# A change to a kernel

A Trainium2 kernel in Tile. Each change is traced through the code before it is run; then its result is given, and at the end why.

## The inputs

From the reference program:

~~~python
D_MODEL = 1024
BATCH = 1
SEQ = 128
DEPTH = 2
DEC_BATCH = 1
DEC_SEQ = 512
PAST_LEN = 128
GRID_W = 64
EPS = 1e-6
N_HEADS = 8
N_KV_HEADS = 2
Q_PER_KV = N_HEADS // N_KV_HEADS
HEAD_DIM = 128
ATTN_Q = N_HEADS * HEAD_DIM
ATTN_KV = N_KV_HEADS * HEAD_DIM
ROPE_THETA = 10000.0
Q_BLOCK = 128
CONV_WIDTH = 512
CONV_K = 3
DN_HEADS = 4
DN_DK = 128
DN_DV = 128
DN_QK = DN_HEADS * DN_DK
DN_VW = DN_HEADS * DN_DV
DN_CONV_K = 3
DN_CHUNK = 64
D_FF = (((8 * D_MODEL + 2) // 3 + 255) // 256) * 256
IN_SIZES = (CONV_WIDTH, CONV_WIDTH, CONV_WIDTH,
            ATTN_Q, ATTN_KV, ATTN_KV,
            DN_QK, DN_QK, DN_VW, DN_VW, 2 * DN_HEADS, 2 * DN_HEADS,
            3 * D_MODEL)
D_IN = sum(IN_SIZES)
SPLIT_IDX = tuple(int(s) for s in np.cumsum(IN_SIZES)[:-1])
kernel_name = 'hybrid_diffusion_trunk_step'
_drawn_inputs = setup_inputs
def setup_inputs(seed: int = 0) -> dict:
    key = jax.random.key(seed)
    ks = jax.random.split(key, 32)
    f32 = jnp.float32
    D = D_MODEL
    def nrm(k, shape, scale):
        return jax.random.normal(k, shape, f32) * scale
    def gain(k, shape):
        return 1.0 + 0.05 * jax.random.normal(k, shape, f32)
    dt = jnp.exp(jax.random.uniform(ks[20], (DEPTH, 2, DN_HEADS), f32, math.log(1e-3), math.log(1e-1)))
    return {
        'x_prompt': nrm(ks[0], (BATCH, SEQ, D), 1.0),
        'x_sample': nrm(ks[1], (DEC_BATCH, DEC_SEQ, D), 1.0),
        'cache_k': nrm(ks[2], (DEC_BATCH, DEPTH, PAST_LEN, N_KV_HEADS, HEAD_DIM), 1.0),
        'cache_v': nrm(ks[3], (DEC_BATCH, DEPTH, PAST_LEN, N_KV_HEADS, HEAD_DIM), 1.0),
        'state_dn': nrm(ks[4], (DEC_BATCH, DEPTH, 2, DN_HEADS, DN_DK, DN_DV), 0.1),
        'c': nrm(ks[5], (DEC_BATCH, D), 1.0),
        'c_ctx': nrm(ks[6], (D,), 1.0),
        'w_mod': nrm(ks[7], (DEPTH, D, 6 * D), D ** -0.5),
        'b_mod': nrm(ks[8], (DEPTH, 6 * D), 0.02),
        'g_pre1': gain(ks[9], (DEPTH, D)),
        'g_post1': gain(ks[10], (DEPTH, D)),
        'g_pre2': gain(ks[11], (DEPTH, D)),
        'g_post2': gain(ks[12], (DEPTH, D)),
        'w_in': nrm(ks[13], (DEPTH, D, D_IN), D ** -0.5),
        'conv_w': nrm(ks[14], (DEPTH, CONV_K, CONV_WIDTH), CONV_K ** -0.5),
        'g_qn': gain(ks[15], (DEPTH, HEAD_DIM)),
        'g_kn': gain(ks[16], (DEPTH, HEAD_DIM)),
        'dn_conv_w': nrm(ks[17], (DEPTH, DN_CONV_K, 2 * DN_QK + DN_VW), DN_CONV_K ** -0.5),
        'dn_a_log': jnp.log(jax.random.uniform(ks[18], (DEPTH, 2, DN_HEADS), f32, 1.0, 16.0)),
        'dn_dt_bias': dt + jnp.log(-jnp.expm1(-dt)),
        'dn_norm_g': gain(ks[19], (DEPTH, DN_DV)),
        'w_pa': nrm(ks[21], (DEPTH, CONV_WIDTH, D), CONV_WIDTH ** -0.5),
        'w_pb': nrm(ks[22], (DEPTH, ATTN_Q, D), ATTN_Q ** -0.5),
        'w_pc': nrm(ks[23], (DEPTH, DN_VW, D), DN_VW ** -0.5),
        'w_o': nrm(ks[24], (DEPTH, D, D), D ** -0.5),
        'w_gate': nrm(ks[25], (DEPTH, D, D_FF), D ** -0.5),
        'w_up': nrm(ks[26], (DEPTH, D, D_FF), D ** -0.5),
        'w_down': nrm(ks[27], (DEPTH, D_FF, D), D_FF ** -0.5),
    }
def setup_inputs(seed=0):
    import zlib
    import numpy as np
    out = dict(_drawn_inputs(seed))
    spreads = {}
    factors = {'cache_k': 6.189, 'cache_v': 5.416, 'state_dn': 2.912, 'g_qn': 8.0, 'dn_norm_g': 4.645}
    for name, (base, spread) in spreads.items():
        noise = np.random.default_rng([zlib.crc32(name.encode()), seed]).standard_normal(out[name].shape)
        drawn = base * np.exp(spread * noise) if base else spread * noise
        out[name] = jnp.asarray(drawn.astype(out[name].dtype))
    for name, factor in factors.items():
        out[name] = (out[name] * factor).astype(out[name].dtype)
    return out
~~~

## The kernel

This version passes the check below. Parts that the changes do not touch are left out, as marked.

~~~python
import math
from contextlib import ExitStack
import concourse.bass as bass
import concourse.tile as tile
from concourse import mybir
from concourse._compat import with_exitstack
F32 = mybir.dt.float32
F32R = mybir.dt.float32r
AF = mybir.ActivationFunctionType
ALU = mybir.AluOpType
AX = mybir.AxisListType
P = 128
NT = 640
HF = NT // 2
D = 1024
KD = D // P
DEPTH = 2
DFF = 2816
KF = DFF // P
NH = 8
EPS = 1e-6
SEGS = (((0, 128, 1), (128, 320, 0)), ((320, 640, 0),))
COL = {"cb": 0, "cc": 512, "cx": 1024, "aq": 1536, "ak": 2560, "av": 2816, "dq": 3072, "dk": 3584,
       "dv": 4096, "dz": 4608, "beta": 5120, "a": 5128, "gate": 5136}
NL, NB = 3, 5
NH_, NC_, NF_, NT_ = 16, 24, 16, 4
NWR, NW = 3, 3
NXO, NRR, NVW, NDG = 3, 3, 2, 2
KEEP = ("C", "C", "C", "C", "E", None)
LEAD = ("C", "C", "C", "C", "E")
F1 = 14
NGB = 4
NPD = 2
NLD = 2
PSQ = (0, 0, 0, 0, 0, 0, 2, 2)
NSQ = (0, 0, 0, 0, 0, 0, 0, 1)
ENDG = (3, 7)
Y_QKV, Y_NAT, Y_EL, Y_INV, Y_SCAN, Y_O = 1.127, 4.215, 1.368, 1.962, 2.959, 2.917
Y_AT, Y_AQ, Y_AK, Y_AKK, Y_DO = 0.446, 1.037, 0.438, 2.07, 2.558
MB = 3
PB, PF = 11.0, 11.0
@with_exitstack
def tile_trunk(ctx: ExitStack, tc: tile.TileContext, I: dict, O: list, layers=DEPTH):
    nc = tc.nc
    V, A, T, G, SY = nc.vector, nc.scalar, nc.tensor, nc.gpsimd, nc.sync
    sb = ctx.enter_context(tc.tile_pool(name="sb", bufs=1))
    pp = ctx.enter_context(tc.tile_pool(name="pp", bufs=1, space=bass.MemoryType.PSUM))
    dr = ctx.enter_context(tc.tile_pool(name="dr", bufs=1, space=bass.MemoryType.DRAM))
    def slot(name, shape=(P, NT), dt=F32, tag="F"):
        n = {"H": NH_, "C": NC_, "F": NF_}[tag]
        return sb.tile(list(shape), dt, tag=tag, name=name, bufs=n)
    def cslot(name, shape=(P, NT), dt=F32):
        return slot(name, shape, dt, "C")
    def half(name, tag="T"):
        return sb.tile([P, HF], F32, tag=tag, name=name, bufs={"T": NT_, "acc": 3, "rs": 2, "xo": NXO}[tag])
    def lbank():
        return pp.tile([P, 512], F32, tag="l", name="l", bufs=NL)
    def bank(name):
        return pp.tile([P, 512], F32, tag="c", name=name, bufs=NB)
    def small(name, shape, bufs, dt=F32):
        return sb.tile(list(shape), dt, tag=name, name=name, bufs=bufs)
    def hv(t, h):
        return t[:, h * HF:(h + 1) * HF]
    CG = ((0, 3), (3, 5))
    def chunked(name, mm, ev):
        for c0, c1 in CG:
            b = bank(name).rearrange("p (c n) -> p c n", c=4)
            for c in range(c0, c1):
                mm(b[:, c - c0, :], c)
            ev(b[:, :c1 - c0, :], c0, c1)
    def split(hi, lo, src):
        A.copy(hi, src)
        V.tensor_sub(lo, src, hi.bitcast(F32))
    def drain(g):
        for _ in g or ():
            pass
    A.preload_act_table_set("natural_log_exp_and_others")
    ident = small("ident", (P, P), 1)
    cst = small("cst", (P, 728), 1)
    ones = small("ones", (P, P), 1)
    onesc = small("onesc", (P, 2), 1)
    eps = small("eps", (P, 1), 1)
    lnq = small("lnq", (P, 1), 1)
    rows = {}
    rows2 = slot("rows2", (32, P))
    V.memset(ones, 1.0)
    V.memset(onesc, 1.0)
    V.memset(eps, EPS)
    V.memset(lnq, -0.5 * math.log(P))
    SY.dma_start(out=ident, in_=I["cst"][:, 0:P])
    def vrow(ap):
        return ap.rearrange("(m p) -> m p", p=P)
    def load_rows(l):
        r = rows[l] = slot("rows", (P, P))
        yield SY.dma_start(out=r[0:48], in_=vrow(I["b_mod"][l]))
        for i, nm in enumerate(("g_pre1", "g_post1", "g_pre2", "g_post2")):
            yield SY.dma_start(out=r[48 + 8 * i:56 + 8 * i], in_=vrow(I[nm][l]))
        yield SY.dma_start(out=r[80:92], in_=I["conv_w"][l].rearrange("t (m p) -> (t m) p", p=P))
        yield SY.dma_start(out=r[92:128], in_=I["dn_conv_w"][l].rearrange("t (m p) -> (t m) p", p=P))
    def rstd(dst, src, scale, post=0.0):
        A.activation(dst, src, AF.Ln, scale=scale, bias=eps)
        A.activation(dst, dst, AF.Exp, scale=-0.5, bias=post)
    def ones_rstd(dst, sq, scale, post=0.0):
        for h in range(2):
            b = bank("osum")[:, :HF]
            T.matmul(b, lhsT=ones, rhs=hv(sq, h), start=True, stop=True)
            A.activation(hv(dst, h), b, AF.Ln, scale=scale, bias=eps)
        A.activation(dst, dst, AF.Exp, scale=-0.5, bias=post)
    def sumsq(accs, src, n):
        if not accs:
            accs.append(half("acc", "acc"))
            A.activation(accs[0], src, AF.Square)
            return
        t = half("sqt")
        A.activation(t, src, AF.Square)
        if n == 1:
            accs.append(t)
        else:
            (V if n == 2 else G).tensor_add(accs[0], accs[0], t)
    def half_rstd(accs, name):
        pr = bank(name)[:, :HF]
        for i, acc in enumerate(accs):
            T.matmul(pr, lhsT=ones, rhs=acc, start=(i == 0), stop=(i == len(accs) - 1))
        r = half("rs", "rs")
        rstd(r, pr, 1.0 / D)
        return r
    def prenorm_sum(src, h):
        accs = []
        for k in range(KD):
            sumsq(accs, hv(src[k], h), PSQ[k])
        return accs
    def prenorm_apply(src, h, r, gs, sh, hh, ks=range(KD)):
        for k in ks:
            if k:
                yield
            hi, lo = hh[k]
            t = half("hv")
            if h == 0:
                V.tensor_mul(t, hv(src[k], h), r)
                f = half("hf")
                for c0, c1, s in SEGS[h]:
                    g_, s_ = gs[:, k, s:s + 1], sh[:, k, s:s + 1]
                    if s:
                        V.tensor_scalar(out=f[:, c0:c1], in0=t[:, c0:c1], scalar1=g_, scalar2=s_, op0=ALU.mult, op1=ALU.add)
                    else:
                        A.activation(f[:, c0:c1], t[:, c0:c1], AF.Identity, scale=g_, bias=s_)
                A.copy(hv(hi, h), f)
                V.tensor_sub(hv(lo, h), f, hv(hi, h).bitcast(F32))
                continue
            s = 0
            V.scalar_tensor_tensor(out=t, in0=hv(src[k], h), scalar=gs[:, k, s:s + 1], in1=r, op0=ALU.mult, op1=ALU.mult)
            A.activation(hv(hi, h), t, AF.Identity, bias=sh[:, k, s:s + 1])
            V.scalar_tensor_tensor(out=hv(lo, h), in0=t, scalar=sh[:, k, s:s + 1], in1=hv(hi, h).bitcast(F32),
                                   op0=ALU.add, op1=ALU.subtract)
    def prenorm_half(src, h, gs, sh, hh):
        accs = prenorm_sum(src, h)
        r = half_rstd(accs, "pn")
        yield
        yield from prenorm_apply(src, h, r, gs, sh, hh)
    xs = [cslot(f"x{k}") for k in range(KD)]
    def load_x(c):
        xn = sb.tile([P, D], F32, tag="E", name="xn", bufs=3)
        src = I["x_prompt"][0] if c == 0 else I["x_sample"][0, (c - 1) * P:c * P]
        SY.dma_start(out=xn, in_=src)
        if c == 0:
            SY.dma_start(out=rows2[0:8], in_=vrow(I["c"][0]))
            SY.dma_start(out=rows2[8:16], in_=vrow(I["c_ctx"]))
        for g in range(2):
            pt = bank("xt")
            for j in range(4):
                T.transpose(pt[:, j * P:(j + 1) * P], xn[:, (4 * g + j) * P:(4 * g + j + 1) * P], ident)
            for j in range(4):
                (A.copy if j % 2 else V.tensor_copy)(xs[4 * g + j][:, c * P:(c + 1) * P], pt[:, j * P:(j + 1) * P])
    load_x(0)
    cols2 = small("cols2", (P, 22), 1)
    pt = bank("c2")
    T.transpose(pt[:, :16], rows2[:16, :], ident[:16, :16])
    A.copy(cols2[:, 0:16], pt[:, :16])
    sc = small("sc", (P, 8, 2), 1)
    e = small("sce", (P, 16), 1)
    A.activation(e, cols2[:, 0:16], AF.Exp, scale=-1.0)
    A.activation(e, e, AF.Ln, bias=1.0)
    A.activation(e, e, AF.Exp, scale=-1.0)
    V.tensor_mul(sc, cols2[:, 0:16].rearrange("p (s k) -> p k s", s=2), e.rearrange("p (s k) -> p k s", s=2))
    for c in range(1, 5):
        load_x(c)
    w00 = {}
    def small_loads():
        yield from load_rows(0)
        for i, nm in enumerate(("g_qn", "g_kn", "dn_norm_g")):
            for l in range(DEPTH):
                yield SY.dma_start(out=rows2[16 + 2 * i + l:17 + 2 * i + l], in_=I[nm][l:l + 1])
    def load_first(p, sl=iter(())):
        for k in range(KD):
            for u in (p, p + 2):
                w = w00[u, k] = slot("wm0", (P, 512), tag="HF"[p])
                SY.dma_start(out=w, in_=I["w_mod"][0, k * P:(k + 1) * P, u * 512:(u + 1) * 512])
                next(sl, None)
    load_first(0, small_loads())
    SY.dma_start(out=cst, in_=I["cst"][:, P:P + 728])
    Ud = (cst[:, 0:P], cst[:, P:2 * P])
    Md = (cst[:, 2 * P:3 * P], cst[:, 3 * P:4 * P])
    MK32 = cst[:, 512:576].rearrange("p (a b) -> p a b", a=2)
    SEL = cst[:, 704:712]
    SELG = cst[:, 712:728]
    MK64 = cst[:, 576:704].rearrange("p (a b) -> p a b", a=2)
    cols = [small(f"cols{i}", (P, P), 1) for i in range(2)]
    def make_cols(l):
        pt = bank("ct")
        T.transpose(pt[:, :P], rows[l], ident)
        A.copy(cols[l], pt[:, :P])
    sums = [prenorm_sum(xs, h) for h in range(2)]
    modst = small("modst", (P, 512), 1)
    G.memset(modst, 0.0)
    modT = [small(f"modT{i}", (P, 48, 2), 1) for i in range(2)]
    gsc = [[small(f"gsc{i}_{n}", (P, 8, 2), 1) for n in range(4)] for i in range(2)]
    def mod_mm(pm, u, k, w):
        T.matmul(pm[32 * u:32 * u + 2, :], lhsT=sc[:, k, :], rhs=w, start=(k == 0), stop=(k == KD - 1))
    def mod_rows(pm, us):
        for u in us:
            (V.tensor_copy if u % 2 else A.copy)(modst[32 * u:32 * u + 2, :], pm[32 * u:32 * u + 2, :])
    def mod_cols(l, t, us):
        pm2 = bank("pm2")
        for b in range(4):
            T.matmul(pm2[:, 8 * b:8 * b + 8], lhsT=modst[:, b * P:(b + 1) * P], rhs=SEL, start=True, stop=True)
        n, us = len(us), slice(us[0], us[-1] + 1, us[1] - us[0])
        V.tensor_tensor(out=modT[l][:, t * 16:t * 16 + 16, :].rearrange("p (u b) s -> p b u s", u=4)[:, :, us, :],
                        in0=pm2[:, 0:32].rearrange("p (b u s) -> p b u s", b=4, u=4)[:, :, us, :],
                        in1=cols[l][:, t * 16:t * 16 + 16].rearrange("p (u b) -> p b u", u=4)[:, :, us].unsqueeze(3)
                        .to_broadcast([P, 4, n, 2]), op=ALU.add)
    def mod_first(p):
        pm = bank("pm")
        for k in range(KD):
            for u in (p, p + 2):
                mod_mm(pm, u, k, w00[u, k])
        if p == 0:
            make_cols(0)
            rr.extend(half_rstd(x, "pn") for x in sums)
            pt = bank("c2")
            T.transpose(pt[:, :22], rows2[:22, :], ident[:22, :22])
            A.copy(cols2[:, 16:22], pt[:, 16:22])
        mod_rows(pm, (p, p + 2))
        mod_cols(0, 0, (p, p + 2))
        ks = slice(4 * p, 4 * p + 4)
        V.scalar_tensor_tensor(out=gsc[0][0][:, ks], in0=modT[0][:, 8 + 4 * p:12 + 4 * p, :], scalar=1.0,
                               in1=cols[0][:, 48 + 4 * p:52 + 4 * p].unsqueeze(2).to_broadcast([P, 4, 2]),
                               op0=ALU.add, op1=ALU.mult)
    def mod_part(l, i):
        pm = None
        n = 0
        for k0 in range(0, KD, MB):
            ws = []
            for k in range(k0, min(k0 + MB, KD)):
                w = sb.tile([P, 1024], F32, tag="E", name="wm", bufs=3)
                SY.dma_start(out=w, in_=I["w_mod"][l, k * P:(k + 1) * P, i * D:(i + 1) * D])
                ws.append((k, w))
            yield
            if pm is None:
                pm = bank("pm")
            for k, w in reversed(ws):
                for u in range(4):
                    T.matmul(pm[32 * u:32 * u + 2, 0:256], lhsT=sc[:, k, :], rhs=w[:, u * 256:(u + 1) * 256],
                             start=(n == 0), stop=(n == KD - 1))
                n += 1
        for u in range(4):
            (V.tensor_copy if u % 2 else A.copy)(modst[32 * u:32 * u + 2, 0:256], pm[32 * u:32 * u + 2, 0:256])
        yield
        pm2 = bank("pm2")
        for b in range(2):
            T.matmul(pm2[:, 8 * b:8 * b + 8], lhsT=modst[:, b * P:(b + 1) * P], rhs=SEL, start=True, stop=True)
        V.tensor_tensor(out=modT[l][:, i * 8:i * 8 + 8, :].rearrange("p (u b) s -> p b u s", u=4),
                        in0=pm2[:, 0:16].rearrange("p (b u s) -> p b u s", b=2, u=4),
                        in1=cols[l][:, i * 8:i * 8 + 8].rearrange("p (u b) -> p b u", u=4).unsqueeze(3)
                        .to_broadcast([P, 2, 4, 2]), op=ALU.add)
        v = modT[l][:, i * 8:i * 8 + 8, :]
        g = {1: (0, 0), 2: (1, 1), 4: (2, 2), 5: (3, 3)}.get(i)
        if g is None:
            return
        gv = cols[l][:, 48 + 8 * g[1]:56 + 8 * g[1]].unsqueeze(2).to_broadcast([P, 8, 2])
        if i in (1, 4):
            V.scalar_tensor_tensor(out=gsc[l][g[0]], in0=v, scalar=1.0, in1=gv, op0=ALU.add, op1=ALU.mult)
        else:
            V.tensor_tensor(out=gsc[l][g[0]], in0=v, in1=gv, op=ALU.mult)
    def wsplit(raw, shape, keep=None):
        if keep:
            hi, lo = slot("wkh", shape, F32R, keep), slot("wkl", shape, F32R, keep)
        else:
            hi = sb.tile(shape, F32R, tag="wh", name="whi", bufs=NW)
            lo = sb.tile(shape, F32R, tag="wl", name="wlo", bufs=NW)
        split(hi, lo, raw)
        return hi, lo
    def wblock(src, nk, keep=None):
        raw = sb.tile([P, nk, P], F32, tag="wr", name="wraw", bufs=NWR)
        SY.dma_start(out=raw, in_=src.rearrange("(k p) f -> p k f", p=P))
        return wsplit(raw, [P, nk, P], keep)
    def mm3(out, wh, wl, ah, al, first, last):
        T.matmul(out, lhsT=wh, rhs=ah, start=first, stop=False)
        T.matmul(out, lhsT=wh, rhs=al, start=False, stop=False)
        T.matmul(out, lhsT=wl, rhs=ah, start=False, stop=last)
    def wblocks(src, nk, keep=None):
        out = []
        k = 0
        if keep == "E":
            hi, lo = [sb.tile([P, 8, P], F32R, tag="E", name="wk", bufs=3) for _ in range(2)]
            for k in range(0, nk, 4):
                raw = sb.tile([P, 4, P], F32, tag="wr", name="wraw", bufs=NWR)
                SY.dma_start(out=raw, in_=src[k * P:(k + 4) * P].rearrange("(k p) f -> p k f", p=P))
                split(hi[:, k:k + 4], lo[:, k:k + 4], raw)
            return [(hi, lo, nk)]
        while k < nk:
            n = min(4, nk - k)
            hi, lo = wblock(src[k * P:(k + n) * P], n, keep)
            out.append((hi, lo, n))
            k += n
        return out
    def lin_half(blocks, acts, h, ev):
        pb = lbank()[:, :HF]
        i = 0
        for hi, lo, nk in blocks:
            for j in range(nk):
                ah, al = acts[i]
                mm3(pb, hi[:, j, :], lo[:, j, :], hv(ah, h), hv(al, h), i == 0, i == len(acts) - 1)
                i += 1
        ev(h, pb)
    def linear(src, acts, ev):
        bl = wblocks(src, len(acts))
        for h in range(2):
            lin_half(bl, acts, h, ev)
    def group(items, side=None):
        bl = [b if callable(b) or isinstance(b, list) else wblocks(b, len(a), k) for b, a, _, k in items]
        for h in range(2):
            for b, (_, a, ev, _) in zip(bl, items):
                if callable(b):
                    b(h)
                else:
                    lin_half(b, a, h, ev)
                if h == 0:
                    next(side or iter(()), None)
            drain(side)
    def sig_ev(dst, keep=None, halves=False):
        def ev(h, pb):
            A.activation(hv(dst, h), pb, AF.Exp, scale=-1.0)
            if keep is not None:
                V.tensor_copy(hv(keep, h), pb)
            if halves:
                sig_tail(hv(dst, h))
            elif h:
                sig_tail(dst)
        return ev
    def sig_tail(dst):
        A.activation(dst, dst, AF.Ln, bias=1.0)
        A.activation(dst, dst, AF.Exp, scale=-1.0)
    def mul_ev(dst, src):
        def ev(h, pb):
            V.tensor_mul(hv(dst, h), hv(src, h), pb)
        return ev
    def copy_ev(dst):
        def ev(h, pb):
            A.copy(hv(dst, h), pb)
        return ev
    def hslots(name, tag):
        return [(slot(f"{name}h{k}", dt=F32R, tag=tag), slot(f"{name}l{k}", dt=F32R, tag=tag)) for k in range(KD)]
    xd = dr.tile([KD, P, NT], F32, name="xd")
    def store_x(src):
        for k in range(KD):
            SY.dma_start(out=xd[k], in_=src[k])
    def lin_res(srcw, acts, ys, gs, keeps, part, after, end=False):
        accs = [[], []]
        n0 = KD - len(keeps)
        def ev(m):
            def f(h, pb):
                src = pb
                if part:
                    src = hv(ys[m], h)
                    V.tensor_add(src, src, pb)
                sumsq(accs[h], src, NSQ[m])
                for c0, c1, s in SEGS[h]:
                    A.mul(ys[m][:, c0:c1], src[:, c0 - h * HF:c1 - h * HF], gs[:, m, s:s + 1])
            return f
        def w(m):
            return srcw[:, m * P:(m + 1) * P]
        for m in range(n0):
            linear(w(m), acts, ev(m))
        bl = [wblocks(w(n0 + i), len(acts), k) for i, k in enumerate(keeps)]
        if end:
            xe = [slot("xe", tag="H") for _ in range(KD)]
            for k in range(KD):
                SY.dma_start(out=xe[k], in_=xd[k])
        def norm(h):
            r = half_rstd(accs[h], "ln")
            for k in range(KD):
                if end:
                    xo = hv(xe[k], h)
                else:
                    xo = half("xo", "xo")
                    SY.dma_start(out=xo, in_=hv(xd[k], h))
                E_ = G if end and k in ENDG else V
                E_.tensor_mul(hv(ys[k], h), hv(ys[k], h), r)
                E_.tensor_add(hv(ys[k], h), hv(ys[k], h), xo)
            yield from after(h)
        side = iter(())
        for h in range(2):
            for i, b in enumerate(bl):
                lin_half(b, acts, h, ev(n0 + i))
                next(side, None)
            drain(side)
            side = norm(h)
            next(side, None)
        return side
    mixd = dr.tile([KD, P, NT], F32, name="mixd")
    sgd = dr.tile([3, KD, P, NT], F32, name="sgd")
    def gate(l, b, m, tag="F"):
        c0 = COL["gate"] + b * D + m * P
        sg = slot("sg", tag=tag)
        linear(I["w_in"][l, :, c0:c0 + P], cur["h"], sig_ev(sg))
        return sg
    def gates(l, b, m0=0, m1=KD):
        for m in range(m0, m1):
            SY.dma_start(out=sgd[b, m], in_=gate(l, b, m))
            gated.add((l, b, m))
            yield 6.5
    gated = set()
    def branch(l, b, acts, wname, first=False, res=None, tag="F"):
        for m in range(KD):
            if (l, b, m) in gated:
                sg = slot("sgl", tag=tag)
                SY.dma_start(out=sg, in_=sgd[b, m])
            else:
                sg = gate(l, b, m, tag)
                yield 6.5
            if not first:
                old = slot("mixo", tag=tag)
                SY.dma_start(out=old, in_=mixd[m])
            linear(I[wname][l, :, m * P:(m + 1) * P], acts, mul_ev(sg, sg))
            if not first:
                V.tensor_add(sg, sg, old)
            if res is None:
                SY.dma_start(out=mixd[m], in_=sg)
            else:
                hi, lo = slot(f"mh{m}", dt=F32R), slot(f"ml{m}", dt=F32R)
                split(hi, lo, sg)
                res.append((hi, lo))
            yield 0.8 * len(acts)
    cur = {}
    def padded(kind):
        t = slot(kind, (P, 643), tag="C" if kind == "padc" else "F")
        G.memset(t[:, 0:1], 0.0)
        G.memset(t[:, 129:130], 0.0)
        G.memset(t[:, 642:643], 0.0)
        return t
    def conv3(dst, t, w):
        V.tensor_scalar_mul(dst, t[:, 0:641], w(0))
        V.scalar_tensor_tensor(out=dst, in0=t[:, 1:642], scalar=w(1), in1=dst, op0=ALU.mult, op1=ALU.add)
        V.scalar_tensor_tensor(out=dst, in0=t[:, 2:643], scalar=w(2), in1=dst, op0=ALU.mult, op1=ALU.add)
    PS = (((0, 128, 1), (128, 320, 130)), ((0, 320, 322),))
    def conv_branch(l, ya):
        hh = cur["h"]
        W = I["w_in"][l]
# ... lines 459 to 463 left out
            def ev_x(h, pb):
                for a, b, o in PS[h]:
                    V.tensor_mul(t[:, o:o + b - a], hv(cc, h)[:, a:b], pb[:, a:b])
# ... lines 467 to 471 left out
            def ev_b(h, pb):
                for a, b, o in PS[h]:
                    V.tensor_mul(hv(z, h)[:, a:b], y[:, o - 1:o - 1 + b - a], pb[:, a:b])
# ... lines 475 to 480 left out
    def qk_rope(dst, src, cos, sin):
        sw = cslot("rsw", (P, 512))
        V.stream_shuffle(sw, src, [i ^ 1 for i in range(32)])
        V.tensor_mul(sw, sw, sin)
        V.tensor_mul(dst, src, cos)
        V.tensor_add(dst, dst, sw)
    def attn_kv(l, kv):
        hh = cur["h"]
        W = I["w_in"][l]
        rt = sb.tile([P, 1024], F32, tag="E", name="rope", bufs=3)
# ... lines 491 to 500 left out
        for i in range(4):
            raw = sb.tile([P, 2, 256], F32, tag="wr", name="wraw", bufs=NWR)
# ... lines 503 to 506 left out
        for c in range(5):
            pt = bank("vn")
            for k in range(KD):
                hi, lo = wb[k // 2]
                ah, al = hh[k]
# ... lines 512 to 514 left out
                T.matmul(pt[:, :256], lhsT=ah[:, cs], rhs=wl, start=False, stop=False)
                T.matmul(pt[:, :256], lhsT=al[:, cs], rhs=wh, start=False, stop=(k == KD - 1))
            if c == 0:
                A.copy(nv, pt[:, :256])
# ... lines 519 to 521 left out
        KT, KP = [], []
        for g in range(2):
            sq, kr, kn = cslot("ksq"), cslot("kr"), cslot("kn")
            def ev_k(h, pb):
                A.activation(hv(sq, h), pb, AF.Square)
                A.activation(hv(kn, h), pb, AF.Identity, scale=cols2[:, 18 + l:19 + l])
# ... lines 528 to 548 left out
    def attn_q(l, h, kv, qs):
        hh = cur["h"]
        W = I["w_in"][l]
        c0 = COL["aq"] + h * P
        sq, qg = cslot("qsq"), cslot("qg")
        def ev_q(h_, pb):
            A.activation(hv(sq, h_), pb, AF.Square)
            A.activation(hv(qg, h_), pb, AF.Identity, scale=cols2[:, 16 + l:17 + l])
# ... lines 557 to 570 left out
    def attn_head(l, h, kv, qs):
# ... lines 572 to 574 left out
        of = slot(f"o{h}")
        hd = slice(g * P, (g + 1) * P)
        def soft(c, parts):
# ... lines 578 to 582 left out
            if len(parts) == 2:
                V.scalar_tensor_tensor(out=nb[:, 0:1], in0=nb[:, 0:1], scalar=nb[:, 1:2], in1=rc, op0=ALU.min, op1=ALU.mult)
            else:
                V.tensor_mul(nb[:, 0:1], nb[:, 0:1], rc)
# ... lines 587 to 600 left out
        def a_prompt():
            psc = bank("psc")[:, :P]
            mm3(psc, qh[:, 0:P], ql[:, 0:P], kp[:, 0, :], kp[:, 1, :], True, True)
            return [soft(0, [psc])]
        def b_prompt(sm_):
            p, dg = sm_[0]
            psc = bank("psp")
            T.matmul(psc[:, 0:P], lhsT=p, rhs=dg, start=True, stop=True)
            pth = cslot("pth", (P, 2, P), F32R)
            split(pth[:, 0, :], pth[:, 1, :], psc[:, 0:P])
            mm3(psc[:, P:2 * P], Vh[0][:, 0, hd], Vl[0][:, 0, hd], pth[:, 0, :], pth[:, 1, :], True, True)
            A.copy(of[:, 0:P], psc[:, P:2 * P])
        def a_sample(pr2):
            out = []
            for c in (1 + 2 * pr2, 2 + 2 * pr2):
                cs = slice(c * P, (c + 1) * P)
                parts = []
                for h_ in range(2):
                    b = bank("sco")[:, :HF]
                    mm3(b, qh[:, cs], ql[:, cs], hv(kh, h_), hv(kl, h_), True, True)
                    parts.append(b)
                out.append(soft(c, parts))
            return out
# ... lines 624 to 647 left out
    gd = [dr.tile([2, 5, 8, P], F32, name=f"gd{l}") for l in range(DEPTH)]
    def dn_gates(l):
        raw = slot("wg", (P, KD, 32), tag="C")
        G.memset(raw, 0.0)
        c0 = COL["beta"]
# ... lines 653 to 660 left out
        def lin(h):
            pb = lbank()[:, :HF]
            for i in range(2):
                for a in range(2):
                    for j in range(4):
                        k = 2 * j + i
                        T.matmul(pb[32 * j:32 * j + 32], lhsT=raw[:, k, :], rhs=hv(hh[k][a], h).bitcast(F32),
                                 start=(i + a == 0), stop=(i + a == 2))
            A.copy(hv(lg, h), pb)
            if h:
                gz.extend(dn_gates_tail(l, lg, dtal))
# ... lines 672 to 706 left out
    def dn_qkv(l, which, h):
        c0 = COL[("dq", "dk", "dv")[which]] + h * P
        t = padded("padc")
        def ev(h_, pb):
            for a, b, o in PS[h_]:
                A.copy(t[:, o:o + b - a], pb[:, a:b])
        return (I["w_in"][l, :, c0:c0 + P], cur["h"], ev, None), t
# ... lines 714 to 726 left out
            def later():
                pr = bank("dqr")
                for c in range(5):
                    T.matmul(pr[:, 2 * c:2 * c + 2], lhsT=sq[:, c * P:(c + 1) * P], rhs=onesc, start=True, stop=True)
                r = rqs[l, h] = small("dqr", (P, 10), 4)
                rstd(r, pr[:, 0:10], 1.0, post=lnq)
# ... lines 733 to 735 left out
    def nat(src, name):
        t = cslot(name, (P, 5, P))
        chunked("nat", lambda o, c: T.transpose(o, src[:, c * P:(c + 1) * P], ident),
                lambda b, c0, c1: A.copy(t[:, c0:c1, :], b))
        return t
    def rowb(l, s, dh):
        t = small("rowb", (P, 5, P), 2)
        SY.dma_start(out=t, in_=gd[l][s, :, dh, :].partition_broadcast(P))
        return t
    def delta_pair(l, hp, gz, out, first=None):
# ... lines 746 to 749 left out
        D32 = sb.tile([P, 32, 32], F32, tag="E", name="D32", bufs=3)
        G.memset(D32[:, 20:32, :], 0.0)
        for h in hs:
# ... lines 753 to 778 left out
            KK, QK = cslot("KK", (P, 5, P)), cslot("QK", (P, 5, P))
# ... lines 780 to 784 left out
            for d in range(2):
# ... lines 786 to 788 left out
                for c in range(5):
                    V.scalar_tensor_tensor(out=Dt[:, c, :], in0=Gb[:, c, :], scalar=kc[:, c, d:d + 1], in1=Md[d],
                                           op0=ALU.subtract, op1=ALU.min)
                last = P - 1 if d == 0 else 0
                egl = small("egl", (P, 5), 4)
# ... lines 794 to 815 left out
        Tt = sb.tile([P, 32, 32], F32, tag="E", name="Tt", bufs=3)
        V.transpose(out=Tt, in_=D32.rearrange("p n b -> p b n"))
        tmp = sb.tile([P, 256], F32, tag="tmpE", name="tmpE", bufs=1)
# ... lines 819 to 826 left out
        RA = sb.tile([P, 32, 32], F32, tag="E", name="RA", bufs=3)
        RB = sb.tile([P, 32, 32], F32, tag="E", name="RB", bufs=3)
        V.transpose(out=RA.rearrange("p n r -> p r n"), in_=Tt)
        V.transpose(out=RB.rearrange("p n c -> p c n"), in_=Tt.rearrange("p r c -> p c r"))
        XT = {}
# ... lines 832 to 911 left out
            else:
                cn = c + 1 if d == 0 else c - 1
                V.scalar_tensor_tensor(out=st[:, cn, :], in0=st[:, c, :], scalar=egl[:, c:c + 1], in1=pst[:, 2, :],
                                       op0=ALU.mult, op1=ALU.add)
        for i in range(5):
            for h in hs:
                for d in range(2):
                    step(h, d, 0 if i == 4 else 1 + i if d == 0 else 4 - i,
                         bank("scan").rearrange("p (a b) -> p a b", a=4))
            yield Y_SCAN
        for h in hs:
            o_ = cslot(f"on{h}", (P, 5, P))
            t_ = cslot("ot", (P, 4, P))
            for d in range(2):
                dh = 4 * d + h
                pq = bank("pqs").rearrange("p (a b) -> p a b", a=4)
                for c in range(1, 5):
                    T.matmul(pq[:, c - 1, :], lhsT=qT[h][:, c * P:(c + 1) * P], rhs=sts[h, d][:, c, :], start=True, stop=True)
                V.tensor_tensor(out=t_ if d else o_[:, 1:5, :], in0=pq,
                                in1=eG[:, 1:5, dh:dh + 1].to_broadcast([P, 4, P]), op=ALU.mult)
            V.tensor_add(o_[:, 1:5, :], o_[:, 1:5, :], t_)
            def mm_av(o, c):
                for d in range(2):
                    T.matmul(o, lhsT=AT[h, d][:, c, :], rhs=vns[h, d][:, c, :], start=(d == 0), stop=(d == 1))
            def ev_av(b, c0, c1):
                if c0 == 0:
                    A.copy(o_[:, 0, :], b[:, 0, :])
                    b, c0 = b[:, 1:, :], 1
                V.tensor_add(o_[:, c0:c1, :], o_[:, c0:c1, :], b)
            chunked("pav", mm_av, ev_av)
            out[h] = o_
            yield Y_O
    def z_item(l, h):
        c0 = COL["dz"] + h * P
        s, z = slot(f"zs{h}"), slot("zz")
        return (I["w_in"][l, :, c0:c0 + P], cur["h"], sig_ev(s, z)), s, z
    def dn_z(l, h, zs, first=None):
        item, s, z = first or z_item(l, h)
        if first is None:
            linear(*item)
        V.tensor_mul(s, s, z)
        zs[h] = s
        yield 6.5
    def dn_out(l, h, on, s):
        ss = small("oss", (P, 5), 2)
        sq = half("osq")[:, :P]
        for c in range(5):
            A.activation(sq, on[:, c, :], AF.Square, scale=rqs[l, h][:, 2 * c:2 * c + 1], accum_out=ss[:, c:c + 1])
        rstd(ss, ss, 1.0 / P)
        V.tensor_mul(ss, ss, rqs[l, h][:, 0:10:2])
        V.tensor_tensor(out=on, in0=on, in1=ss.unsqueeze(2).to_broadcast([P, 5, P]), op=ALU.mult)
        r = slot(f"yc{h}")
        def ev(b, c0, c1):
            V.scalar_tensor_tensor(out=r[:, c0 * P:c1 * P], in0=b.rearrange("p c n -> p (c n)"), scalar=cols2[:, 20 + l:21 + l],
                                   in1=s[:, c0 * P:c1 * P], op0=ALU.mult, op1=ALU.mult)
        chunked("onT", lambda o, c: T.transpose(o, on[:, c, :], ident), ev)
        return r
    def resplit(fs, tag):
        out = []
        for i, f in enumerate(fs):
            hi, lo = slot(f"rsh{i}", dt=F32R, tag=tag), slot(f"rsl{i}", dt=F32R, tag=tag)
            split(hi, lo, f)
            out.append((hi, lo))
        return out
    def ffn(l, h2, f0, f1, acts, lead=(), side=None):
        def w(f, up):
            return I["w_up" if up else "w_gate"][l, :, f * P:(f + 1) * P]
        ss = {}
        seq = [(f, up) for f in range(f0, f1) for up in (0, 1)]
        def ev(f, up):
            if not up:
                tg = "F" if f - f0 < (len(lead) + 1) // 2 else "C"
                ss[f] = slot("fs", tag=tg), slot("fg", tag=tg)
                return sig_ev(*ss[f], halves=f - f0 < (len(lead) + 1) // 2)
            s, g = ss[f]
            def e(h, pb):
                if f - f0 < len(lead) // 2:
                    V.tensor_mul(hv(s, h), hv(s, h), hv(g, h))
                elif h == 0:
                    V.tensor_mul(s, s, g)
                V.tensor_mul(hv(s, h), hv(s, h), pb)
                if h:
                    tg = "F" if f - f0 < 8 else "C"
                    hi, lo = slot(f"ah{f}", dt=F32R, tag=tg), slot(f"al{f}", dt=F32R, tag=tg)
                    split(hi, lo, s)
                    acts.append((hi, lo))
            return e
        if lead:
            group([(w(f, up), h2, ev(f, up), k) for (f, up), k in zip(seq, lead)], side)
        for f, up in seq[len(lead):]:
            linear(w(f, up), h2, ev(f, up))
            yield 6.5
    def chain(*gens):
        for g in gens:
            yield from g
    def run(main, fill=None, rate=1.0):
        tm = tf = 0.0
        for c in main:
            tm += c * rate
            while fill is not None and tf < tm:
                try:
                    t = next(fill)
                except StopIteration:
                    fill = None
                    break
                if t is None:
                    tf = tm
                    break
                tf += t
        return fill
    def weave(main, side, period):
        done = 0.0
        for c in main:
            yield c
            done += c or 0.0
            while done >= period:
                done -= period
                next(side, None)
    def fill_down(l, acts, part):
        for m in range(KD):
            linear(I["w_down"][l, 0:F1 * P, m * P:(m + 1) * P], acts, copy_ev(part[m]))
            yield 0.8 * len(acts)
    def out_half(src, h):
        for g in range(2):
            for c in ((0, 1), (2, 3, 4))[h]:
                dst = O[0][0][0] if c == 0 else O[0][1][0, (c - 1) * P:c * P]
                yo = slot("yo", (P, 512))
                pt = bank("yt")
                for j in range(4):
                    T.transpose(pt[:, j * P:(j + 1) * P], src[4 * g + j][:, c * P:(c + 1) * P], ident)
                (V.tensor_copy if h and g and c % 2 else A.copy)(yo, pt)
                SY.dma_start(out=dst[:, g * 512:(g + 1) * 512], in_=yo)
                yield
    hh = hslots("h", "H")
    rr = []
    def first_norm(h, p):
        drain(prenorm_apply(xs, h, rr[h], gsc[0][0], modT[0][:, 0:8, :], hh, range(4 * p, 4 * p + 4)))
    def lead(l):
        item, gz = dn_gates(l)
        qkv = [(w, dn_qkv(l, w, 0)) for w in (1, 0, 2)]
        z0 = z_item(l, 0)
        items = [item] + [x[1][0][:3] + ("C",) for x in qkv] + [z0[0] + ("E",)]
        return gz, [(w, (None, x[1])) for w, x in qkv], z0, items
    cur["h"] = hh
    for p in range(2):
        mod_first(p)
        if p == 0:
            first = lead(0)
            for i in range(1, NLD):
                w, a, ev, k = first[3][i]
                first[3][i] = wblocks(w, KD, k), a, ev, k
            load_first(1)
        first_norm(0, p)
    for p in range(2):
        first_norm(1, p)
    side = None
    for l in range(layers):
        cur["h"] = hh
        on, zs, ya, yf, kv, o, mix, qs = {}, {}, [], [], [], [], [], {}
        gz, qkv, z0, items = first or lead(l)
        first = None
        group(items, side)
        store_x(xs)
        def mainc():
            for hp in range(2):
                yield from delta_pair(l, hp, gz, on, qkv if hp == 0 else None)
                for h in (2 * hp, 2 * hp + 1):
                    yf.append(dn_out(l, h, on[h], zs[h]))
                    yield Y_DO
            yield from attn_kv(l, kv)
            yield from attn_q(l, 0, kv, qs)
            pend = []
            for h in range(NH):
                stages, of = attn_head(l, h, kv, qs)
                for n, (fa, fb, pr2) in enumerate(stages):
                    args = () if pr2 is None else (pr2,)
                    sm_ = fa(*args)
                    yield Y_AT
                    pend.append((fb, args, sm_))
                    if len(pend) > NPD:
                        f_, a_, s_ = pend.pop(0)
                        f_(*a_, s_)
                        yield Y_AT
                    if n == 0 and h + 1 < NH:
                        yield from attn_q(l, h + 1, kv, qs)
                o.append(of)
            for f_, a_, s_ in pend:
                f_(*a_, s_)
        def fillc():
            yield from dn_z(l, 0, zs, z0)
            yield from dn_z(l, 1, zs)
            yield from conv_branch(l, ya)
            for h in (2, 3):
                yield from dn_z(l, h, zs)
            yield from branch(l, 0, ya, "w_pa", True)
            yield from gates(l, 2)
            yield from gates(l, 1, 0, NGB)
            while len(yf) < 4:
                yield None
            yield from weave(branch(l, 2, resplit(yf, "F"), "w_pc"), mods, PB)
        mods = chain(*[mod_part(0, i) for i in (2, 3, 4)]) if l == 0 else iter(())
        drain(run(mainc(), fillc()))
        oo = resplit(o, "C")
        drain(weave(branch(l, 1, oo, "w_pb", res=mix, tag="C"), mods, PB))
        drain(mods)
        ys = [cslot(f"y{k}") for k in range(KD)]
        h2 = hslots("h2", "H")
        side = lin_res(I["w_o"][l], mix, ys, gsc[l][1], KEEP, False,
                lambda h: prenorm_half(ys, h, gsc[l][2], modT[l][:, 24:32, :], h2))
        mods = iter(())
        if l + 1 < layers:
            drain(load_rows(l + 1))
            make_cols(l + 1)
            mods = chain(mod_part(l, 5), *[mod_part(l + 1, i) for i in range(6)])
        acts, acts2 = [], []
        g = ffn(l, h2, 0, F1, acts, LEAD, side)
        next(g)
        store_x(ys)
        drain(weave(g, mods, PF))
        part = [cslot(f"pt{m}") for m in range(KD)]
        drain(weave(chain(fill_down(l, acts, part), ffn(l, h2, F1, KF, acts2)), mods, PF))
        drain(mods)
        if l + 1 < layers:
            hh = hslots("h", "H")
            after = lambda h: prenorm_half(part, h, gsc[l + 1][0], modT[l + 1][:, 0:8, :], hh)
        else:
            after = lambda h: out_half(part, h)
        side = lin_res(I["w_down"][l, F1 * P:], acts2, part, gsc[l][3], KEEP, True, after, l + 1 == layers)
        xs = part
    drain(side)
_INS = ['x_prompt', 'x_sample', 'cache_k', 'cache_v', 'state_dn', 'c', 'c_ctx', 'w_mod', 'b_mod', 'g_pre1', 'g_post1',
        'g_pre2', 'g_post2', 'w_in', 'conv_w', 'g_qn', 'g_kn', 'dn_conv_w', 'dn_a_log', 'dn_dt_bias', 'dn_norm_g',
        'w_pa', 'w_pb', 'w_pc', 'w_o', 'w_gate', 'w_up', 'w_down']
_OUTS = [((1, 128, 1024), 'float32'), ((1, 512, 1024), 'float32'), ((1, 2, 128, 2, 128), 'float32'),
         ((1, 2, 128, 2, 128), 'float32'), ((1, 2, 2, 4, 128, 128), 'float32')]
def _constants():
    import numpy as np
    i = np.arange(P)
    row, col = i[:, None], i[None, :]
    big = np.float32(3e38)
    cst = np.zeros((P, 856), np.float32)
    cst[:, 0:128] = np.eye(P)
    cst[:, 128:256] = row <= col
    cst[:, 256:384] = row >= col
    cst[:, 384:512] = np.where(col >= row, big, -1e30)
    cst[:, 512:640] = np.where(col <= row, big, -1e30)
    cst[:, 640:704] = (row // 32) % 2 == (col[:, :64] // 32)
    cst[:, 832:840] = row == 32 * (col[:, :8] // 2) + col[:, :8] % 2
    cst[:, 840:856] = row % 32 == col[:, :16]
    cst[:, 704:832] = row // 64 == col // 64
    t = np.arange(512)
    inv = (np.float32(10000.0) ** (-np.arange(32, dtype=np.float32) / np.float32(32))).astype(np.float32)
    ang = np.concatenate([(t // 64).astype(np.float32)[:, None] * inv, (t % 64).astype(np.float32)[:, None] * inv], 1)
    cos, sin = np.cos(ang).T, np.sin(ang).T
    rope = np.zeros((P, 1024), np.float32)
    rope[0::2, :512] = cos
    rope[1::2, :512] = cos
    rope[0::2, 512:] = -sin
    rope[1::2, 512:] = sin
    return cst, rope
def kernel(**inputs):
    import numpy as _np
    import concourse.bacc as _bacc
    import concourse.tile as _tile
    from concourse import mybir as _mybir
    from concourse.bass_utils import run_bass_kernel_spmd as _run
    nc = _bacc.Bacc("TRN2", target_bir_lowering=False, num_devices=1)
    arrays, args = {}, {}
    cst, rope = _constants()
    for name in _INS + ["cst", "rope"]:
        a = cst if name == "cst" else rope if name == "rope" else _np.ascontiguousarray(inputs[name])
        arrays[f"in_{name}_dram"] = a
        args[name] = nc.dram_tensor(f"in_{name}_dram", a.shape, _mybir.dt.from_np(a.dtype), kind="ExternalInput").ap()
    outs = []
    for i, (shape, dtype) in enumerate(_OUTS):
        dt = _mybir.dt.from_np(_np.dtype(dtype))
        outs.append(nc.dram_tensor(f"out_{i}_dram", shape, dt, kind="ExternalOutput").ap())
    with _tile.TileContext(nc) as tc:
        tile_trunk(tc, args, [(outs[0], outs[1]), outs[2], outs[3], outs[4]])
    r = _run(nc, [arrays], core_ids=[0])
    return tuple(r.results[0][f"out_{i}_dram"] for i in range(len(_OUTS)))
~~~

## The check

Each version is built for the chip and then run in the instruction-level simulator with its race detector on. The run must end, and the outputs must be finite and agree with the reference within bounds. A version can fail by a data race, a semaphore race, a deadlock, NaN or inf, wrong values, a read of memory that it has not written, or a refusal by the build. The simulator fills memory that was never written with NaN and refuses most reads of bytes that still belong to an earlier tile. Tile gives a tile its slot at its first write; tiles of one tag take their slots in the order in which the code first writes them, while other ready work may be reordered; a deadlock over slots is found when the kernel is built.

## Change 1, to the kernel above

~~~diff
--- before.py
+++ after.py
@@ -37,8 +37,7 @@
 ENDG = (3, 7)
 Y_QKV, Y_NAT, Y_EL, Y_INV, Y_SCAN, Y_O = 1.127, 4.215, 1.368, 1.962, 2.959, 2.917
 Y_AT, Y_AQ, Y_AK, Y_AKK, Y_DO = 0.446, 1.037, 0.438, 2.07, 2.558
-MB = 3
-PB, PF = 11.0, 11.0
+PB, PF = 8.0, 11.5
 @with_exitstack
 def tile_trunk(ctx: ExitStack, tc: tile.TileContext, I: dict, O: list, layers=DEPTH):
     nc = tc.nc
@@ -245,12 +244,12 @@
         V.scalar_tensor_tensor(out=gsc[0][0][:, ks], in0=modT[0][:, 8 + 4 * p:12 + 4 * p, :], scalar=1.0,
                                in1=cols[0][:, 48 + 4 * p:52 + 4 * p].unsqueeze(2).to_broadcast([P, 4, 2]),
                                op0=ALU.add, op1=ALU.mult)
-    def mod_part(l, i):
+    def mod_part(l, i, mb=3):
         pm = None
         n = 0
-        for k0 in range(0, KD, MB):
+        for k0 in range(0, KD, mb):
             ws = []
-            for k in range(k0, min(k0 + MB, KD)):
+            for k in range(k0, min(k0 + mb, KD)):
                 w = sb.tile([P, 1024], F32, tag="E", name="wm", bufs=3)
                 SY.dma_start(out=w, in_=I["w_mod"][l, k * P:(k + 1) * P, i * D:(i + 1) * D])
                 ws.append((k, w))
@@ -1109,7 +1108,7 @@
             while len(yf) < 4:
                 yield None
             yield from weave(branch(l, 2, resplit(yf, "F"), "w_pc"), mods, PB)
-        mods = chain(*[mod_part(0, i) for i in (2, 3, 4)]) if l == 0 else iter(())
+        mods = chain(mod_part(0, 2, 2), mod_part(0, 3, 2), mod_part(0, 4)) if l == 0 else iter(())
         drain(run(mainc(), fillc()))
         oo = resplit(o, "C")
         drain(weave(branch(l, 1, oo, "w_pb", res=mix, tag="C"), mods, PB))
~~~

### Trace

1. The hunks in order.
   - The constants: `MB` is removed, `PB` goes 11.0 to 8.0, and `PF` goes 11.0 to 11.5. They set how often `weave` calls `next(side, None)`.
   - `mod_part(l, i, mb=3)`: the batch size becomes an argument. It touches "wm" tiles (tag "E", bufs=3, 4 KiB per partition) and one "pm" bank (tag "c", 5 bufs).
   - `mods` in layer 0: parts 2 and 3 take mb=2, part 4 keeps 3.

2. Names. Every printed use of `MB` was in `mod_part`, and both are now `mb`. The lists and default bind correctly. The seven parts after `make_cols(l + 1)` still get 3.

3. Does mb=2 cover all k with correct flags? `range(0, 8, 2)` gives 0, 2, 4, 6. The first batch runs k=1, 0 under `reversed(ws)`, the middle ones 3, 2 and 5, 4, the last 7, 6. `n` runs 0 to 7, so `start` is at n=0 (k=1) and `stop` at n=7 (k=6). The same `k` picks both `sc[:, k, :]` and its weight tile, so the sum is complete in a different order. With mb=3 the batches are 3, 3, 2, again eight terms.

4. Can the four `u` groups clear each other's bits? Each writes `pm[32 * u:32 * u + 2, 0:256]`, its own quadrant. The Trainium skill's PSUM page makes the clearing region bank × written quadrants, so the groups are independent. `pm` stays open across three yields rather than two, but it is a live tile with its own bank.

5. When does `mods` advance inside `fillc`? `gates(l, 2)` has put all m in `gated`, so `branch(l, 2, ...)` yields 0.8*4 = 3.2 eight times, 25.6 in all. At 8.0 `next` fires at 9.6, 16.0 and 24.0: three times, before twice. The calls do: load k 0, 1; open `pm`, multiply, load 2, 3; multiply, load 4, 5. Part 2 is unfinished there.

6. Could this block on tag "E" if it falls within attention? `attn_kv` makes `rt` on "E"; how long it lives is in left out lines. In the worst case it holds one of three slots. A mb=2 batch takes the other two. Its successors are requested after the previous batch's matmuls in the code, and those need only loaded tiles, `sc` and `pm`. So 1+2 = 3 slots suffice. Before, a batch of three would have needed all of them. The demand at this place falls.

7. Does the mb=3 part 4 reach attention? Parts 2 and 3 take five yields each (four batches and one after the `modst` copies). Calls 1 to 10 stop inside them, and only call 11 starts part 4. Three calls occur in `fillc`, so part 4 starts after `drain(run(mainc(), fillc()))`, where all attention code has been issued and no later reader of `rt` is created.

8. Branch 1: four gated m yield 6.4, and four yield 6.5 and 6.4, 77.2 in all. That is nine calls at 8.0, twelve in total. The remainder goes to `drain(mods)`, before `lin_res` with its "E" keep and before `gsc[l][1]`, `gsc[l][2]` and `modT[l][:, 24:32, :]` are read. Thus parts 2, 3 and 4 are all written before their readers in the code.

9. Banks: could an open `pm` starve others? It takes one of five. `a_sample` has two "sco" banks per `soft`; `b_prompt` has one. `soft` and `b_sample` are left out, but the code pairs `parts` per chunk, and four banks remain. `linear` uses tag "l". `pm` itself waits on no later bank: its weights come by step 6.

10. `modst` is one buffer. The row copies of part 3 overwrite what part 2's `pm2` matmuls read; Tile orders that write after the reads. Rows outside the two per quadrant keep the memset zeros.

11. `PF`: the first weave has 22 yields of 6.5 = 143, so 12 calls (before 13). The second has 89.6 + 104 = 193.6. Seven parts need 28 yields; any tail goes to `drain(mods)`, ahead of `hslots("h", "H")` and `lin_res` reading `gsc[l][3]`. The lead blocks on "E" are consumed by `group` before `next(g)` returns, so a weight batch waits on them only for matmuls that stand ahead of it in the code.

12. Space: no tile or tag grows. The riskiest new access is the earlier loading of "wm" beside `rt`; `mod_part(0, 2, 2)` closes it, with two tiles per batch. The left-out attention lines keep a small residue of doubt about slots. The forecast is that the version passes.

Verdict before the run: it passes the check (chance of passing: 88 in 100).

### Result

The version passed the check. It also gave the right result on a Trainium2 chip.

## Why change 1 passed

A near version deadlocked:

~~~text
DeadlockException: Deadlock detected!
Tile xo_10340 (needed by I-10341, InstDMACopy from kernel.py::396) is waiting for a slot of tag 'xo' (without tag= or offset=, a tile's tag is its name) of pool 'sb' (bufs=3); all of that tag's slots are held by xo_10328, xo_10332, xo_10336.
Tile wm_7819 (needed by I-7820, InstDMACopy from kernel.py::255) is waiting for a slot of tag 'E' of pool 'sb' (bufs=3); all of that tag's slots are held by rope_5741, wm_7815, wm_7817.
[cut]
~~~

From that version to this one:

~~~diff
--- before.py
+++ after.py
@@ -38,5 +38,4 @@
 Y_QKV, Y_NAT, Y_EL, Y_INV, Y_SCAN, Y_O = 1.127, 4.215, 1.368, 1.962, 2.959, 2.917
 Y_AT, Y_AQ, Y_AK, Y_AKK, Y_DO = 0.446, 1.037, 0.438, 2.07, 2.558
-MB = 3
 PB, PF = 8.0, 11.5
 @with_exitstack
@@ -246,10 +245,10 @@
                                in1=cols[0][:, 48 + 4 * p:52 + 4 * p].unsqueeze(2).to_broadcast([P, 4, 2]),
                                op0=ALU.add, op1=ALU.mult)
-    def mod_part(l, i):
+    def mod_part(l, i, mb=3):
         pm = None
         n = 0
-        for k0 in range(0, KD, MB):
+        for k0 in range(0, KD, mb):
             ws = []
-            for k in range(k0, min(k0 + MB, KD)):
+            for k in range(k0, min(k0 + mb, KD)):
                 w = sb.tile([P, 1024], F32, tag="E", name="wm", bufs=3)
                 SY.dma_start(out=w, in_=I["w_mod"][l, k * P:(k + 1) * P, i * D:(i + 1) * D])
@@ -1110,5 +1109,5 @@
                 yield None
             yield from weave(branch(l, 2, resplit(yf, "F"), "w_pc"), mods, PB)
-        mods = chain(*[mod_part(0, i) for i in (2, 3, 4)]) if l == 0 else iter(())
+        mods = chain(mod_part(0, 2, 2), mod_part(0, 3, 2), mod_part(0, 4)) if l == 0 else iter(())
         drain(run(mainc(), fillc()))
         oo = resplit(o, "C")
~~~

The rule is Tile's, shown by the message: a tile needs a free slot of its tag, and tag "E" has `bufs=3`. The place most at risk is `mods` advancing in `fillc` while `rt` (name "rope") is live. The near version loads three "wm" per batch, so rope plus three needs four slots. Its message shows this: `wm_7819` waits while `rope_5741`, `wm_7815` and `wm_7817` hold all three. The ids step by two, which fits one batch.

`for k, w in reversed(ws)` puts the matmul of the last-loaded tile first, so the two held tiles are likely not released before the third arrives. Why rope stays held rests on left-out attention lines; likely its remaining readers stand behind those matmuls. The waiting xo tile is likely downstream.

Here `mod_part(0, 2, 2)` and `mod_part(0, 3, 2)` ask for two: 1+2 = 3 fits. Parts 2 and 3 have five yields each, so part 4 at mb=3 starts only at call 11. Three calls fall in `fillc`, and the rest come after the attention code is issued. The term order changes, but all eight k remain in the sum with one start and one stop.

The trace in hindsight. The forecast was right. Step 6 decided it: rope plus a two-tile batch is 1+2 = 3 slots; step 7 kept the mb=3 part 4 out of attention. Step 5 is false only in "24.0": the sums move by 3.2, so the calls come at 9.6, 16.0 and 25.6, the third on the last yield; the count of three stands. Steps 6, 9 and 12 lean on left-out attention lines for rope's lifetime and bank use. The pass settles both slot doubts for this schedule, and the near version confirms that rope does hold a slot when a batch is requested. The message does not say which batch stalled.

To carry over. When a change moves generator-driven weight loads earlier, add the largest batch of a shared tag to every longer-lived tile of that tag live there, and compare with `bufs`. Count yields to see which batch size can reach that region.
